# A change to a kernel

A Trainium2 kernel in raw Bass for eight cores. Each change is traced through the code before it is run; then its result is given, and at the end why.

## The inputs

From the reference program:

~~~python
D_MODEL = 1024
BATCH = 8
SEQ = 2048
DEPTH = 2
DEC_BATCH = 128
DEC_SEQ = 1
PAST_LEN = 16384
PAGE_SIZE = 128
N_MIXERS = 2
N_LAYERS_A = (DEPTH + 1) // 2
N_LAYERS_B = DEPTH // 2
D_FF = 2816
CONV_A_WIDTH = 31
CONV_B_WIDTH = 3
RMS_EPS = 1e-6
LN_EPS = 1e-5
FFN_RES_WEIGHT = 0.5
kernel_name = "hybrid_conformer_shortconv_decoder_step"
def setup_inputs(seed: int = 0) -> dict:
    key = jax.random.key(seed)
    ks = iter(jax.random.split(key, 32))
    f32 = jnp.float32
    D = D_MODEL
    def nrm(shape, scale):
        return jax.random.normal(next(ks), shape, f32) * scale
    def gain(shape):
        return 1.0 + 0.02 * jax.random.normal(next(ks), shape, f32)
    return {
        "x_prompt": nrm((BATCH, SEQ, D), 1.0),
        "x_sample": nrm((DEC_BATCH, DEC_SEQ, D), 1.0),
        "state_conv_a": nrm((N_LAYERS_A, DEC_BATCH, CONV_A_WIDTH - 1, D), 1.0),
        "state_conv_b": nrm((N_LAYERS_B, DEC_BATCH, CONV_B_WIDTH - 1, D), 1.0),
        "ffn1_norm": gain((DEPTH, D)),
        "ffn1_w_gate": nrm((DEPTH, D, D_FF), D ** -0.5),
        "ffn1_w_up": nrm((DEPTH, D, D_FF), D ** -0.5),
        "ffn1_w_down": nrm((DEPTH, D_FF, D), D_FF ** -0.5),
        "mix_norm": gain((DEPTH, D)),
        "ffn2_norm": gain((DEPTH, D)),
        "ffn2_w_gate": nrm((DEPTH, D, D_FF), D ** -0.5),
        "ffn2_w_up": nrm((DEPTH, D, D_FF), D ** -0.5),
        "ffn2_w_down": nrm((DEPTH, D_FF, D), D_FF ** -0.5),
        "final_norm": gain((D,)),
        "a_w_pw1": nrm((N_LAYERS_A, D, 2 * D), D ** -0.5),
        "a_b_pw1": nrm((N_LAYERS_A, 2 * D), 0.02),
        "a_w_dw": nrm((N_LAYERS_A, CONV_A_WIDTH, D), CONV_A_WIDTH ** -0.5),
        "a_b_dw": nrm((N_LAYERS_A, D), 0.02),
        "a_ln_g": gain((N_LAYERS_A, D)),
        "a_ln_b": nrm((N_LAYERS_A, D), 0.02),
        "a_w_pw2": nrm((N_LAYERS_A, D, D), D ** -0.5),
        "a_b_pw2": nrm((N_LAYERS_A, D), 0.02),
        "b_w_in": nrm((N_LAYERS_B, D, 3 * D), D ** -0.5),
        "b_w_conv": nrm((N_LAYERS_B, CONV_B_WIDTH, D), CONV_B_WIDTH ** -0.5),
        "b_w_out": nrm((N_LAYERS_B, D, D), D ** -0.5),
    }
~~~

## The kernel

This version passes the check below. Parts that the changes do not touch are left out, as marked.

~~~python
import collections
import contextlib
import numpy as np
import concourse.bass as bass
import concourse.mybir as mybir
from concourse.bass_utils import run_bass_kernel_spmd
F32 = mybir.dt.float32
BF16 = mybir.dt.bfloat16
U8 = mybir.dt.uint8
I16 = mybir.dt.int16
U32 = mybir.dt.uint32
AF = mybir.ActivationFunctionType
# ... lines 13 to 17 left out
SEQ = 2048
NSAMP = 16
TT = SEQ + NSAMP
KC = 8
# ... lines 22 to 24 left out
NT = len(TILES)
# ... lines 26 to 45 left out
C_BDW8 = 416
# ... lines 47 to 49 left out
PH = 8
PW = SEQ // PH
PAIRS = 4
# ... lines 53 to 55 left out
TAPW = 8 * NTAP * 32
# ... lines 57 to 60 left out
DG_SLOTS = 4
NSLOT = 6
SLOT_ELEMS = 2048
HB_W = 2080
O_X = 0
O_XN = O_X + KC * TT * 4
O_HB = O_XN + KC * TT * 2
O_WR = O_HB + KC * HB_W * 2
O_CONST = O_WR + NSLOT * SLOT_ELEMS * 2
O_SEL = O_CONST + NCONST * 4
O_ONES = O_SEL + 64
O_ST = O_ONES + 256
O_RS = O_ST + 4096
O_SQ = O_RS + 4096
O_S = O_SQ + 8192
O_CB = O_S
O_DG = O_CB + 16384
# ... lines 78 to 98 left out
NORM_AFTER_UPDATE = {2: 1, 3: 2, 6: 3, 9: 4, 10: 5, 13: 6}
NORM_GAIN = [C_FFN1N[0], C_MIXN[0], C_FFN2N[0], C_FFN1N[1], C_MIXN[1], C_FFN2N[1], C_FINN]
# ... lines 101 to 109 stand in the diff
        self.name = name
        self.step = step
# ... lines 112 to 117 left out
    def up(self, *key):
        self.total += self.step
        self.clock[self.by] = self.clock.get(self.by, 0) + self.step
        assert self.value.setdefault(key, self.total) == self.total, (self.name, key)
        self.place[key] = self.clock[self.by]
        return self.handle, self.step
    def at(self, *key):
        return self, self.value.get(key, self.step), self.place.get(key, self.step)
# ... lines 126 to 128 left out
    def new(self, *marks):
        out = []
        for mark in marks:
            if mark is None:
                continue
            sig, value, place = mark
            if self.covered.get(sig.by, 0) < place:
                self.covered[sig.by] = place
                out.append((sig.handle, value))
        return out
    def must(self, mark):
        sig, value, place = mark
        self.covered[sig.by] = max(self.covered.get(sig.by, 0), place)
        return sig.handle, value
# ... lines 143 to 151 left out
    for cp in range(4):
# ... lines 153 to 156 left out
    for half in range(2):
# ... lines 158 to 160 left out
    for cp in range(4):
        for kind in "chb":
# ... lines 163 to 167 left out
class Order:
# ... lines 169 to 187 left out
    def queue_norm(self, n, ti, rest=0):
# ... lines 189 to 222 left out
        bank = self.stat()
# ... lines 224 to 258 left out
        for i, (j, ti) in enumerate(order):
# ... lines 260 to 276 left out
        for ti in range(NT):
# ... lines 278 to 289 left out
    def ffn(self, f, hold=3):
        rate = 4 if f == 1 else 2
        for gi, (j0, n) in enumerate(FFN_GROUPS):
# ... lines 293 to 309 left out
            else:
                yield from self.tiled_final_stage("down", FFN_FIRST_UPDATE[f] + gi, (f, gi))
                for mp in range(4):
# ... lines 313 to 340 stand in the diff
        yield "state_in", 0
        yield "state_in", 1
        for i in range(DG_SLOTS):
            yield "taps", i
        for cp in range(4):
            for it, (cc, ti) in enumerate(FIRST_ORDER if cp == 0 else NORMAL_ORDER):
                c = cp * 2 + cc
                yield from self.need(ti)
                yield "pw1", c, ti, self.bank(), self.bank(), self.st()
                yield from self.pump(3, hold=cp == 0 and it < 3)
# ... lines 351 to 358 stand in the diff
        yield ("nap",)
# ... lines 360 to 366 stand in the diff
            yield "conv", i, b
            if DG_SLOTS <= i + 3 < NITEM:
                yield "taps", i + 3
# ... lines 370 to 425 stand in the diff
                self.nbanks = 6
                for half in range(2):
                    yield "refill", ("zs", half), ("z_relay", PAIRS - 1, half)
            for m in range(KC):
# ... lines 430 to 438 stand in the diff
                    yield from tail_step((ti - 1) * KC + m)
                yield from self.pump(1)
# ... lines 441 to 452 left out
        for ti in range(NT):
# ... lines 454 to 457 left out
        for cp in range(KC // 2):
# ... lines 459 to 493 left out
SLOT, FOLLOWS = ring_slots()
# ... lines 495 to 500 left out
def emit(nc, signals):
    def din(name, shape):
        return nc.dram_tensor(name, list(shape), F32, kind="ExternalInput").ap()
    def dout(name, shape):
        return nc.dram_tensor(name, list(shape), F32, kind="ExternalOutput").ap()
# ... lines 506 to 521 left out
    nap = dout("nap", [D, 30])
    nas = dout("nas", [D, NSAMP * 30])
# ... lines 524 to 529 stand in the diff
    w_down = [w_f1d[0], w_f2d[0], w_f1d[1], w_f2d[1]]
    xsrc = xT.rearrange("(c p) t -> p c t", p=128)
# ... lines 532 to 534 left out
    psum = es.enter_context(nc.psum_tensor("ps", [128, 8, 512], F32))
    def view(off, shape, dt):
        isz = 4 if dt in (F32, U32) else 2
        n = int(np.prod(shape))
        v = arena[:, off:off + n * isz].bitcast(dt)
        if len(shape) == 2:
            return v.rearrange("p (a b) -> p a b", a=shape[0])
        if len(shape) == 3:
            return v.rearrange("p (a b c) -> p a b c", a=shape[0], b=shape[1])
        return v
    X = view(O_X, [KC, TT], F32)
    XN = view(O_XN, [KC, TT], BF16)
    HB = view(O_HB, [KC, HB_W], BF16)
    WR = view(O_WR, [NSLOT, SLOT_ELEMS], BF16)
    CONST = view(O_CONST, [NCONST], F32)
    ONES = view(O_ONES, [128], BF16)
    ST = view(O_ST, [2, 512], F32)
# ... lines 552 to 561 left out
    DG = view(O_DG, [DG_SLOTS, TAPW], BF16)
# ... lines 563 to 580 left out
    SBI = view(O_SB + 2112, [KC, NSAMP * 2], F32)
    TAS = view(O_SB + 3136, [NSAMP], F32)
# ... lines 583 to 592 stand in the diff
        return CONST[:, c0:c0 + n]
    clock = {}
    def signal(by, name, step=1):
        sig = signals.setdefault(name, Signal(by, name, step))
        sig.bind(es.enter_context(nc.semaphore(name)), clock)
        return sig
    def landing(name):
        return signal(name, name, 16)
    consts_in = landing("consts_in")
    taps_cast = [landing("taps_cast%d" % k) for k in range(8)]
    taps_in = [landing("taps_in%d" % s) for s in range(DG_SLOTS)]
    x_in = {(ti, j): landing("x_in%d_%d" % (ti, j)) for ti in range(NT) for j in range(X_PIECES[ti])}
    half_in = [landing("half_in%d" % v) for v in range(2)]
    unit_in = [landing("unit_in%d" % s) for s in range(NSLOT)]
    sa_in = [landing("sa_in%d" % s) for s in range(2)]
# ... lines 608 to 613 stand in the diff
    stored = landing("stored")
    in_summed = signal("pe", "in_summed")
# ... lines 616 to 619 left out
    pw1ed = signal("pe", "pw1ed")
    convolved = signal("pe", "convolved")
# ... lines 622 to 626 left out
    behind = {"products": produced, "down": downed, "pw1": pw1ed, "pw2": pw2ed, "in_proj": projected, "bout": bouted}
# ... lines 628 to 630 left out
    rooted = signal("act", "rooted")
    silued = signal("act", "silued")
# ... lines 633 to 638 stand in the diff
    last_u = signal("act", "last_u")
    tap2_done = signal("act", "tap2_done")
# ... lines 641 to 660 left out
    sample_squared = signal("pool", "sample_squared")
# ... lines 662 to 686 left out
        for upd, after in NORM_AFTER_UPDATE.items():
# ... lines 688 to 691 left out
        t0, w = TILES[ti]
# ... lines 693 to 699 left out
    def root_of(n, ti, bank):
        w = TILES[ti][1]
        return RS[:, 1, 0:w] if split_norm(n, ti) else psum[:, bank, 0:w]
    def norm_ring(n):
        return {0: SQ0, 2: SQA}.get(n, SQF)
    def norm_acc(n, ti):
        if n == 0 and ti == 3:
            return ACCB3
        if n == 2 and ti % 2 == 0:
# ... lines 709 to 725 stand in the diff
        return cpair(i).rearrange("p a (h t) -> p (a h) t", h=2)
    def zs_part(half):
        return WR[:, SLOT["zs", half], :].rearrange("p (c t) -> p c t", c=KC)
    def last_phases(ti):
        t0 = TILES[ti][0]
        return [q for q in range(PH) if t0 <= (q + 1) * PW - 4 < t0 + prompt_part(ti)]
    def v_end(c, ti):
        return v_made.at(c, ti, "samples" if ti == NT - 1 else last_phases(ti)[-1])
# ... lines 734 to 736 left out
        return TILES[ti][1] if ti < NT - 1 else LASTP
    def tensor(e):
# ... lines 739 to 744 stand in the diff
                for x in early[:-1]:
                    e.wait_ge(*x)
                mm = e.matmul(psum[:, b, 0:w], lhs, rhs, start=(k == 0), stop=(k == len(terms) - 1))
                for x in early[-1:]:
                    mm._wait_ge(*x)
            if done is not None:
                mm.then_inc(*done)
        def xn_terms(unit, half, n, ti, first):
# ... lines 753 to 756 left out
        def unit_mark(unit, half=1):
# ... lines 758 to 762 left out
        for what, *a in Order().whole():
# ... lines 764 to 796 left out
            elif what == "down":
# ... lines 798 to 802 left out
                first = [freed.get(b), gated.at(f, j0 + n - 1, ti), unit_mark(ud)]
# ... lines 804 to 814 left out
            elif what == "pw1":
# ... lines 816 to 818 left out
                group(ba, w, xn_terms(ua, c % 2, 1, ti, [unit_mark(ua), freed.get(ba)]), None)
                group(bg, w, xn_terms(ug, c % 2, 1, ti, [unit_mark(ug), freed.get(bg)]), pw1ed.up(c, ti))
                freed[bg] = sigmoided.at(c, ti)
                freed[ba] = v_end(c, ti)
            elif what == "conv":
# ... lines 824 to 830 stand in the diff
                    for j in range(n):
                        for g in range(4):
                            mm = e.matmul(psum[32 * g:32 * g + 32, b, h * PW:(h + 1) * PW], DGW[:, sl * 8 + h * 4 + g, j, :],
                                          V8[:, (2 * cp + h) * 8 + half * 4 + g, VPAD - j:VPAD - j + PW],
                                          start=(j == 0), stop=(j == n - 1), tile_position=(0, 32 * g))
                            if h == 0 and j == 0 and g == 0:
# ... lines 837 to 843 stand in the diff
                s1b, s2b = ln_banks(q)
                early = new(*((freed.get(s1b), freed.get(s2b)) if c == 0 else ()), sel_set.at(0), ln_squared.at(i))
                for x in early:
                    e.wait_ge(*x)
                for bk, mv, c_first in ((s1b, CBB, 1), (s2b, CQ, 0)):
                    if bk == s1b and c % 2 == 0:
                        continue
                    cols = half_cols(mv[:, i % 4, :])
                    for h in range(2):
                        for g in range(4):
                            mm = e.matmul(psum[32 * g:32 * g + 32, bk, 0:PW], SEL, cols[:, h, :], start=(c == c_first and h == 0),
                                          stop=(c == KC - 1 and h == 1), tile_position=(0, 32 * g))
                mm.then_inc(*ln_summed.up(i))
                if c == KC - 1:
                    freed[s1b] = z_centred.at(i - 1)
                    freed[s2b] = z_scaled.at(i - 1)
# ... lines 860 to 866 stand in the diff
                ti, m, b = a
# ... lines 868 to 876 stand in the diff
                freed[b] = updated.at(PW2_UPDATE, m, ti)
            elif what == "in_proj":
                kind, c, ti, b = a
                unit = ("bin", kind, c // 2)
                group(b, TILES[ti][1], xn_terms(unit, c % 2, 4, ti, [unit_mark(unit), freed.get(b)]), projected.up(kind, c, ti))
                if kind == "c":
                    freed[b] = c_copied.at(c, ti)
                elif kind == "h":
# ... lines 885 to 887 left out
            elif what == "bout":
                m, ti, b = a
                t0, w = TILES[ti]
                unit = ("bout", m // 2)
                wv = slot_view(unit)
                first = [freed.get(b), y_made.at(KC - 1, ti, "tile" if ti < NT - 1 else "samples"), unit_mark(unit)]
# ... lines 894 to 896 left out
    def scalar(e):
        waits = Waits()
        new, must = waits.new, waits.must
# ... lines 900 to 907 left out
        for what, *a in Order().whole():
# ... lines 909 to 918 left out
            elif what == "square":
# ... lines 920 to 936 left out
                if m >= 3 and on_pool(n, ti, m - 3):
                    c = m - 3
                    e.activation(out=X[:, c, t0:t0 + w], in_=X[:, c, t0:t0 + w], func=AF.Copy, scale=ccol(NORM_GAIN[n] + c))._wait_ge(
                        *must(squared.at(n, ti, c))).then_inc(*gained.up(c))
            elif what == "norm_root":
# ... lines 942 to 945 left out
                e.activation(out=RS[:, 0, 0:w], in_=psum[:, bank, 0:w], func=AF.Ln, scale=1.0 / D, bias=ccol(C_EPS_RMS))._wait_ge(
# ... lines 947 to 949 left out
                e.activation(out=root_of(n, ti, bank), in_=RS[:, 0, 0:w], func=AF.Exp, scale=-0.5)._wait_ge(
# ... lines 951 to 959 left out
            elif what == "gate":
# ... lines 961 to 964 left out
                e.activation(out=ST[:, s, 0:w], in_=psum[:, bg, 0:w], func=AF.Silu)._wait_ge(
                    *must(produced.at(f, j, ti))).then_inc(*silued.up(f, j, ti))
                st_freed[s] = gated.at(f, j, ti)
            elif what == "pw1":
# ... lines 969 to 972 left out
                e.activation(out=ST[:, s, 0:w], in_=psum[:, bg, 0:w], func=AF.Sigmoid, bias=ccol(C_BPW1 + 8 + c), scale=1.0)._wait_ge(
                    *must(pw1ed.at(c, ti))).then_inc(*sigmoided.up(c, ti))
                st_freed[s] = v_end(c, ti)
            elif what == "sample_conv":
                (c,) = a
                sl = c % 2
                e.activation(out=SO[:, :, 0:29], in_=SA[:, sl, :, 1:30], func=AF.Copy)._wait_ge(
                    *must(sample_conved.at(c, 1))).then_inc(*state_shifted.up(c, 0))
                e.activation(out=SO[:, :, 29], in_=VS[:, c, :], func=AF.Copy)._wait_ge(
                    *must(v_made.at(c, NT - 1, "samples"))).then_inc(*state_shifted.up(c, 1))
            elif what == "conv_start":
                for x in new(st_freed[0], st_freed[1], squares_read):
# ... lines 985 to 998 stand in the diff
                    e.wait_ge(*x)
                e.activation(out=MV[:, 0, 0:w], in_=psum[:, s1b, 0:w], func=AF.Square, scale=1.0 / D)._wait_ge(
                    *must(sample_summed.at(a[0][1]) if key == "samples" else ln_summed.at(key * KC + KC - 1))).then_inc(*mean_squared.up(key))
                sample_mean_read = variance.at(key)
            elif what in ("ln_root", "sample_root"):
                key, w, s2b = (a[0], PW, ln_banks(a[0])[1]) if what == "ln_root" else ("samples", NSAMP, a[0][1])
                for x in new(roots_free):
                    e.wait_ge(*x)
                e.activation(out=RS[:, 0, 0:w], in_=MV[:, 1, 0:w], func=AF.Ln, scale=1.0, bias=ccol(C_EPS_LN))._wait_ge(
                    *must(variance.at(key))).then_inc(*logged.up("ln", key))
                e.activation(out=psum[:, s2b, 0:w], in_=RS[:, 0, 0:w], func=AF.Exp, scale=-0.5)._wait_ge(
                    *must(logged.at("ln", key))).then_inc(*rooted.up("ln", key))
                roots_free = rooted.at("ln", key)
            elif what == "z_silu":
                (i0,) = a
# ... lines 1014 to 1020 stand in the diff
                        e.activation(out=zs_part(half)[:, c, :], in_=half_cols(cslot(i))[:, h, :], func=AF.Silu,
                                     bias=ccol(C_LNB8 + c * 2 + half), scale=ccol(C_LNG8 + c * 2 + half))._wait_ge(
                            *must(z_scaled.at(i0))).then_inc(*ln_silued.up(i, h))
            elif what == "sample_norm":
                e.activation(out=XN[:, :, SEQ:SEQ + NSAMP], in_=CSB, func=AF.Silu)._wait_ge(
                    *must(sample_normed.at(3))).then_inc(*ln_silued.up("samples"))
            elif what == "a_end":
                st_freed = [ln_silued.at(20, 1), ln_silued.at(21, 1)]
                after_a = sample_mean_read
            elif what == "u":
# ... lines 1031 to 1034 left out
                e.activation(out=ST[:, s, 0:w], in_=psum[:, bc, 0:w], func=AF.Copy)._wait_ge(
                    *must(projected.at("c", c, ti))).then_inc(*c_copied.up(c, ti))
                st_freed[s] = u_made.at(c, ti, "tile" if ti < NT - 1 else "samples")
            elif what == "u_states":
# ... lines 1039 to 1041 left out
                e.activation(out=UBL[:, c, :], in_=UR[:, c % 2, PW * (PH - 1) - 1:SEQ:PW], func=AF.Copy)._wait_ge(
                    *must(u_made.at(c, NT - 1, "tile"))).then_inc(*last_u.up(c, 0))
                e.activation(out=SBO4[:, c, :, 0], in_=SBI4[:, c, :, 1], func=AF.Copy)
                e.activation(out=SBO4[:, c, :, 1], in_=US[:, c, :], func=AF.Copy)._wait_ge(
                    *must(u_made.at(c, NT - 1, "samples"))).then_inc(*last_u.up(c, 1))
            elif what == "short_conv":
# ... lines 1048 to 1055 left out
                e.activation(out=t_of(c), in_=UR[:, c % 2, :], func=AF.Copy, scale=WCB[:, c, 2:3])._wait_ge(
# ... lines 1057 to 1059 left out
                e.activation(out=TAS, in_=US[:, c, :], func=AF.Copy, scale=WCB[:, c, 2:3])._wait_ge(
                    *must(u_made.at(c, NT - 1, "samples"))).then_inc(*tap2_done.up(c, 1))
    def vector(e):
        waits = Waits()
        new, must = waits.new, waits.must
        squares_read = None
        mean_read = None
        e.memset(ONES, 1.0).then_inc(*ones_set.up(0))
        for what, *a in Order().whole():
# ... lines 1069 to 1081 left out
            elif what == "gate":
# ... lines 1083 to 1085 left out
                e.tensor_tensor(out=HB[:, jj, t0:t0 + w], in0=ST[:, s, 0:w], in1=psum[:, bu, 0:w], op=ALU.mult)._wait_ge(
                    *must(silued.at(f, j, ti))).then_inc(*gated.up(f, j, ti))
            elif what == "down":
# ... lines 1089 to 1093 left out
                e.scalar_tensor_tensor(out=X[:, m, t0:t0 + w], in0=psum[:, b, 0:w], scalar=0.5, in1=X[:, m, t0:t0 + w],
                                       op0=ALU.mult, op1=ALU.add)._wait_ge(
# ... lines 1096 to 1101 left out
            elif what == "pw1":
# ... lines 1103 to 1107 left out
                e.scalar_tensor_tensor(out=VST[:, c % 4, t0:t0 + wp], in0=psum[:, ba, 0:wp], scalar=ccol(C_BPW1 + c),
                                       in1=ST[:, s, 0:wp], op0=ALU.add, op1=ALU.mult)._wait_ge(
                    *must(sigmoided.at(c, ti))).then_inc(*v_made.up(c, ti, "tile"))
                for q in last_phases(ti):
                    o = (q + 1) * PW - 4 - t0
                    e.scalar_tensor_tensor(out=VLAST[:, c, :, q], in0=psum[:, ba, o:o + 4], scalar=ccol(C_BPW1 + c),
                                           in1=ST[:, s, o:o + 4], op0=ALU.add, op1=ALU.mult).then_inc(*v_made.up(c, ti, q))
                if ti == NT - 1:
                    e.scalar_tensor_tensor(out=VS[:, c, :], in0=psum[:, ba, wp:wp + NSAMP], scalar=ccol(C_BPW1 + c),
                                           in1=ST[:, s, wp:wp + NSAMP], op0=ALU.add, op1=ALU.mult).then_inc(*v_made.up(c, ti, "samples"))
            elif what == "sample_conv":
                (c,) = a
                sl = c % 2
                for x in new(sa_in[sl].at(c), nas_out.at(c - 1) if c else None):
                    e.wait_ge(*x)
                e.tensor_tensor(out=SO[:, :, :], in0=SA[:, sl], in1=WDW[:, c, 0:30].unsqueeze(1).broadcast_to([128, NSAMP, 30]),
                                op=ALU.mult).then_inc(*sample_conved.up(c, 0))
                e.tensor_reduce(out=TA_S, in_=SO[:, :, :], axis=AX.X, op=ALU.add)._wait_ge(
                    *must(sample_conved.at(c, 0))).then_inc(*sample_conved.up(c, 1))
                e.scalar_tensor_tensor(out=TB_S, in0=VS[:, c, :], scalar=WDW[:, c, 30:31], in1=TA_S, op0=ALU.mult, op1=ALU.add)._wait_ge(
                    *must(sample_conved.at(c, 1))).then_inc(*sample_conved.up(c, 2))
                e.tensor_scalar(out=CSB[:, c, :], in0=TB_S, scalar1=ccol(C_BDW + c), scalar2=None, op0=ALU.add)._wait_ge(
                    *must(sample_conved.at(c, 2))).then_inc(*sample_conved.up(c, 3))
# ... lines 1131 to 1136 stand in the diff
                                       op0=ALU.mult, op1=ALU.subtract)._wait_ge(*must(mean_squared.at(key))).then_inc(*variance.up(key))
            elif what == "z_mean":
                (i,) = a
                s1b = ln_banks(CONV_ITEMS[i][0])[0]
                e.scalar_tensor_tensor(out=pair_quarters(i), in0=psum[:, s1b:s1b + 1, 0:PW].broadcast_to([128, 4, PW]), scalar=-1.0 / D,
                                       in1=pair_quarters(i), op0=ALU.mult, op1=ALU.add).then_inc(*z_centred.up(i))
            elif what == "z_root":
# ... lines 1144 to 1150 left out
            elif what == "sample_norm":
                (banks,) = a
                bc = [128, KC, NSAMP]
                e.scalar_tensor_tensor(out=CSB, in0=psum[:, banks[0]:banks[0] + 1, 0:NSAMP].broadcast_to(bc), scalar=-1.0 / D, in1=CSB,
                                       op0=ALU.mult, op1=ALU.add)._wait_ge(*must(rooted.at("ln", "samples"))).then_inc(*sample_normed.up(0))
                e.tensor_tensor(out=CSB, in0=CSB, in1=psum[:, banks[1]:banks[1] + 1, 0:NSAMP].broadcast_to(bc), op=ALU.mult)._wait_ge(
# ... lines 1157 to 1159 left out
                e.tensor_tensor(out=CSB, in0=CSB, in1=CONST[:, C_LNB:C_LNB + KC].unsqueeze(2).broadcast_to(bc), op=ALU.add)._wait_ge(
                    *must(sample_normed.at(2))).then_inc(*sample_normed.up(3))
            elif what == "pw2_update":
# ... lines 1163 to 1166 left out
                e.scalar_tensor_tensor(out=X[:, m, t0:t0 + w], in0=psum[:, b, 0:w], scalar=ccol(C_BPW2 + m), in1=X[:, m, t0:t0 + w],
                                       op0=ALU.add, op1=ALU.add)._wait_ge(*must(pw2ed.at(ti, m))).then_inc(*updated.up(PW2_UPDATE, m, ti))
            elif what == "u":
# ... lines 1170 to 1175 left out
                e.tensor_tensor(out=UR[:, ub, t0:t0 + wp], in0=ST[:, s, 0:wp], in1=psum[:, bh, 0:wp], op=ALU.mult)._wait_ge(
                    *must(projected.at("h", c, ti))).then_inc(*u_made.up(c, ti, "tile"))
                if ti == NT - 1:
                    for x in new(sb_in.at(0)):
                        e.wait_ge(*x)
                    e.tensor_tensor(out=US[:, c, :], in0=ST[:, s, wp:wp + NSAMP], in1=psum[:, bh, wp:wp + NSAMP],
                                    op=ALU.mult).then_inc(*u_made.up(c, ti, "samples"))
            elif what == "short_conv":
# ... lines 1184 to 1188 left out
                e.scalar_tensor_tensor(out=TR[:, PW:SEQ], in0=u[:, 0:SEQ - PW], scalar=WCB[:, c, 1:2], in1=TR[:, PW:SEQ],
                                       op0=ALU.mult, op1=ALU.add)._wait_ge(*must(tap2_done.at(c, 0)))
                e.scalar_tensor_tensor(out=TR[:, 1:PW], in0=u[:, (PH - 1) * PW:PH * PW - 1], scalar=WCB[:, c, 1:2], in1=TR[:, 1:PW],
                                       op0=ALU.mult, op1=ALU.add).then_inc(*short_conved.up(c, "tap1"))
                e.scalar_tensor_tensor(out=TR4[:, 0:2, 1:PW], in0=u4[:, PH - 2:PH, 0:PW - 1], scalar=WCB[:, c, 0:1], in1=TR4[:, 0:2, 1:PW],
                                       op0=ALU.mult, op1=ALU.add)._wait_ge(*must(short_conved.at(c, "tap1")))
                e.scalar_tensor_tensor(out=TR[:, 2 * PW:SEQ], in0=u[:, 0:SEQ - 2 * PW], scalar=WCB[:, c, 0:1], in1=TR[:, 2 * PW:SEQ],
                                       op0=ALU.mult, op1=ALU.add).then_inc(*short_conved.up(c))
                e.scalar_tensor_tensor(out=TBS, in0=SBI4[:, c, :, 1], scalar=WCB[:, c, 1:2], in1=TAS, op0=ALU.mult, op1=ALU.add)._wait_ge(
                    *must(tap2_done.at(c, 1))).then_inc(*sample_short.up(c, 0))
                e.scalar_tensor_tensor(out=TSS[:, c, :], in0=SBI4[:, c, :, 0], scalar=WCB[:, c, 0:1], in1=TBS, op0=ALU.mult,
                                       op1=ALU.add)._wait_ge(*must(sample_short.at(c, 0))).then_inc(*sample_short.up(c, 1))
# ... lines 1201 to 1213 left out
            elif what == "bout":
# ... lines 1215 to 1218 left out
                e.tensor_tensor(out=X[:, m, t0:t0 + w], in0=psum[:, b, 0:w], in1=X[:, m, t0:t0 + w], op=ALU.add)._wait_ge(
                    *must(bouted.at(m, ti))).then_inc(*updated.up(BOUT_UPDATE, m, ti))
    def gpsimd(e):
        waits = Waits()
        new = waits.new
# ... lines 1224 to 1226 left out
        ln_read = [None] * 4
        def load_unit(u):
            if u[0] == "zs":
                return
            e.dma_start(out=slot_view(u), in_=unit_source(u)).then_inc(*unit_in[SLOT[u]].up(u))
        for x in new(x_in[0, 0].at(0)):
            e.wait_ge(*x)
        for half in range(2):
# ... lines 1235 to 1240 left out
        for ti in range(2, NT):
# ... lines 1242 to 1244 left out
        for what, *a in Order().whole():
            if what == "square":
# ... lines 1247 to 1256 left out
                last = m == (KC - 3 if split_norm(n, ti) else KC - 1)
# ... lines 1258 to 1265 left out
                e.tensor_tensor(out=out[:, 0:w], in0=other[:, 0:w], in1=mine[:, 0:w], op=ALU.add).then_inc(*added.up(n, ti, m))
# ... lines 1267 to 1277 left out
                n, ti, bank = a
                acc_read[norm_acc(n, ti) is not ACCB] = norm_summed.at(n, ti)
# ... lines 1280 to 1288 stand in the diff
                            in_=wtaps[4 * k:4 * k + 4].rearrange("i p m -> (i p) m")).then_inc(*taps_cast[k].up(0))
# ... lines 1290 to 1296 stand in the diff
                e.tensor_tensor(out=CQ[:, r, :], in0=cslot(i), in1=cslot(i), op=ALU.mult).then_inc(*ln_squared.up(i))
                ln_read[r] = ln_summed.at(i)
            elif what == "sample_squares":
# ... lines 1300 to 1302 left out
                e.tensor_tensor(out=CQ_S, in0=CSB, in1=CSB, op=ALU.mult).then_inc(*sample_squared.up(0))
    def sync(e):
        waits = Waits()
        new = waits.new
        load_x(e, 0)
        e.dma_start(out=CONST, in_=consts).then_inc(*consts_in.up(0))
        for what, *a in Order().whole():
# ... lines 1310 to 1312 left out
            elif what == "pw1":
                c, ti, ba, bg, s = a
                rows = slice(c * 128, (c + 1) * 128)
                if c == KC - 1 and ti == NT - 2:
                    for x in new(v_made.at(c, ti, "tile")):
                        e.wait_ge(*x)
                    e.dma_start(out=vb[rows, 0:HEAD], in_=VST[:, c % 4, 0:HEAD]).then_inc(*relay_head.up(0))
                if ti == NT - 1:
                    t0 = HEAD if c == KC - 1 else 0
# ... lines 1322 to 1331 stand in the diff
                q, half = a
# ... lines 1333 to 1343 stand in the diff
                    e.wait_ge(*x)
                e.dma_start(out=nas[c * 128:(c + 1) * 128, :], in_=SO.rearrange("p s k -> p (s k)")).then_inc(*nas_out.up(c))
# ... lines 1346 to 1350 left out
            elif what == "relay_in":
                (c,) = a
                vbc = vb[c * 128:(c + 1) * 128, :].rearrange("(g r) (q t) -> q r g t", g=8, q=PH)
                for q in range(PH):
                    for x in new(relay_head.at(0) if c == KC - 1 and q * PW < HEAD else relay_out[c].at(0)):
                        e.wait_ge(*x)
                    e.dma_start(out=V8[16 * q:16 * q + 16, c * 8:c * 8 + 8, VPAD:VW], in_=vbc[q]).then_inc(*relay_in[c].up(q))
# ... lines 1358 to 1418 left out
def _pack_taps(inp):
# ... lines 1420 to 1423 left out
    for i, (pair, _) in enumerate(CONV_ITEMS):
        cp, half = conv_part(i)
# ... lines 1426 to 1439 left out
def _run(inp, trace=False):
# ... lines 1441 to 1445 left out
    taps = _pack_taps(inp)
# ... lines 1447 to 1457 left out
    for b in range(NCORES):
        sl = slice(b * NSAMP, (b + 1) * NSAMP)
# ... lines 1460 to 1471 left out
def kernel(**inputs):
# ... lines 1473 to 1480 left out
    for b, r in enumerate(res.results):
        sl = slice(b * NSAMP, (b + 1) * NSAMP)
# ... lines 1483 to 1490 left out
~~~

## The check

Each version is built for the chip and then run in the instruction-level simulator with its race detector on. The run must end, and the outputs must be finite and agree with the reference within bounds. A version can fail by a data race, a semaphore race, a deadlock, NaN or inf, wrong values, a read of memory that it has not written, or a refusal by the build. The simulator fills memory that was never written with NaN and refuses most reads of bytes that still belong to an earlier tile. The race detector takes semaphore waits and drains, with what follows from them, as order. Queue order serves between TensorE's matmuls and transposes, except in the row-tile case below; on another engine it does not order a compute instruction's write after an earlier compute instruction's read, whatever the distance. It also counts as data races, when nothing orders them, two engines on one PSUM bank and 32-partition quadrant, reads included; two matmuls from different row tiles of one tiling mode into one bank and quadrant; and two Pool instructions in which different Q7 cores both read or both write the same 16 partitions, the cores being counted from each operand's start partition. A wait on an engine's compute instruction covers its earlier compute instructions. Most reads of SBUF or PSUM bytes last written under another tensor's name are refused, padding included.

## Change 1, to the kernel above

~~~diff
--- before.py
+++ after.py
@@ -101,9 +101,13 @@
 FINAL = 6
 CONV_ITEMS = [(q, k) for q in range(PAIRS) for k in range(KC)]
 NITEM = len(CONV_ITEMS)
+FIRST_PARTS = [(0, 0), (0, 1), (1, 0), (1, 1), (2, 0), (3, 0), (2, 1), (3, 1)]
+RING = 14
+LAG = 3
+EARLY_TAPS = 8
 def conv_part(i):
     q, k = CONV_ITEMS[i]
-    return (k // 2, k % 2) if q == 0 else (k % 4, k // 4)
+    return FIRST_PARTS[k] if q == 0 else (k % 4, k // 4)
 class Signal:
     def __init__(self, by, name, step=1):
         self.by = by
@@ -313,28 +317,25 @@
                     yield "refill", (f, "down", j0, mp), ("down", f, gi, KC - 1, NT - 1)
     def ln_vector(self, q, c):
         i0 = q * KC
-        if c == 2:
+        if c == 3:
+            yield "ln_root", q
             yield "z_mean", i0
-        elif c == 3:
+        elif c == 4:
             yield "z_mean", i0 + 2
             yield "z_root", i0
-        elif c == 4:
+        elif c == 5:
             yield "z_root", i0 + 2
-        elif c in (5, 7):
-            yield "z_mean", i0 + (4 if c == 5 else 6)
         elif c in (6, 8):
-            yield "z_root", i0 + (4 if c == 6 else 6)
+            yield "z_mean", i0 + (4 if c == 6 else 6)
+        elif c in (7, 9):
+            yield "z_root", i0 + (4 if c == 7 else 6)
     def ln_scalar(self, q, c):
-        if c == 2:
-            yield "ln_root", q
-        elif c in (3, 4, 6, 8):
-            yield "z_silu", q * KC + {3: 0, 4: 2, 6: 4, 8: 6}[c]
+        if c in (4, 5, 7, 9):
+            yield "z_silu", q * KC + {4: 0, 5: 2, 7: 4, 9: 6}[c]
     def z_relay(self, q, c):
-        if c == 6 and q > 0:
+        if c == (8 if q == 0 else 6):
             yield "z_relay", q, 0
-        elif c == 9:
-            if q == 0:
-                yield "z_relay", q, 0
+        elif c == 10:
             yield "z_relay", q, 1
     def mixer_a(self):
         yield ("a_start",)
@@ -351,8 +352,8 @@
                 if ti == NT - 1:
                     if c == KC - 1:
                         yield "relay_in", c
-                    yield "sample_conv", c
                     if c < KC - 1:
+                        yield "sample_conv", c
                         yield "relay_in", c
             yield "refill", ("pw1", "a", cp), ("pw1", c, NT - 1)
             yield "refill", ("pw1", "g", cp), ("pw1", c, NT - 1)
@@ -360,7 +361,7 @@
         self.nbanks = 4
         self.next_bank = 0
         yield ("conv_start",)
-        pw2_at = {20: 0, 21: 1, 22: 2, 23: 3, 25: 4, 27: 5, 29: 6, 31: 7}
+        pw2_at = {22: 0, 23: 1, 24: 2, 25: 3, 27: 4, 28: 5, 30: 6, 31: 7}
         update = None
         for i, (q, c) in enumerate(CONV_ITEMS):
             b = self.bank()
@@ -370,56 +371,53 @@
             if update is not None:
                 yield update
                 update = None
-            lq, lc = (q - 1, c) if c >= 2 else (q - 2, c + KC)
+            lq, lc = (q - 1, c) if c >= LAG else (q - 2, c + KC)
             if lq >= 0:
                 yield from self.ln_vector(lq, lc)
-            if i == 1:
+            if i == 4:
                 yield ("sample_squares",)
-            elif i == 5:
+            elif i == 8:
                 sb = self.bank(), self.bank()
                 yield "sample_sum", sb
                 yield "sample_mean_square", sb
                 yield "sample_var", sb
                 yield "sample_root", sb
-            elif i == 6:
+            elif i == 9:
                 yield "sample_norm", sb
             yield "evict", i, b
             yield "ln_square", i
+            if i == 2:
+                yield "sample_conv", KC - 1
             if lq >= 0:
                 yield from self.ln_scalar(lq, lc)
                 yield from self.z_relay(lq, lc)
-            if i >= 2:
-                yield "ln_sum", i - 2
-            if c == 1 and q > 0:
+            if i >= LAG:
+                yield "ln_sum", i - LAG
+            if c == LAG - 1 and q > 0:
                 yield "ln_mean_square", q - 1
                 yield "ln_var", q - 1
             if i in pw2_at:
                 b2 = self.bank()
                 yield "pw2", 0, pw2_at[i], b2
                 update = "pw2_update", 0, pw2_at[i], b2
-        tail_ln = {3: 2, 4: 3, 6: 4, 7: 5, 8: 6, 9: 7, 10: 8}
         def tail_step(k):
-            if k == 0:
-                yield from self.ln_vector(PAIRS - 2, 8)
-                yield from self.ln_scalar(PAIRS - 2, 8)
-                yield "z_relay", PAIRS - 2, 1
-                yield "ln_sum", NITEM - 2
-            elif k == 1:
+            if k < 2:
+                yield from self.ln_vector(PAIRS - 2, 8 + k)
+                yield from self.ln_scalar(PAIRS - 2, 8 + k)
+                if k == 1:
+                    yield "z_relay", PAIRS - 2, 1
+                yield "ln_sum", NITEM - LAG + k
+            elif k == 2:
                 yield "ln_sum", NITEM - 1
                 yield "ln_mean_square", PAIRS - 1
                 yield "ln_var", PAIRS - 1
-                yield from self.ln_scalar(PAIRS - 1, 2)
-            elif k in tail_ln:
-                yield from self.ln_vector(PAIRS - 1, tail_ln[k])
-                if k > 3:
-                    yield from self.ln_scalar(PAIRS - 1, tail_ln[k])
-                if k == 6:
-                    yield "z_relay", PAIRS - 1, 0
-                elif k == 10:
-                    yield "z_relay", PAIRS - 1, 1
+            elif k < 10:
+                yield from self.ln_vector(PAIRS - 1, k)
+                yield from self.ln_scalar(PAIRS - 1, k)
+                if k in (5, 9):
+                    yield "z_relay", PAIRS - 1, k // 9
         yield update
         sums = {(2, 3): 0, (3, 2): 1, (4, 1): 2, (4, 7): 3}
-        tail_squares = {3: (0, 1), 4: (2, 3), 5: (4,), 6: (5, 6), 7: (7,)}
         nxt = NORM_AFTER_UPDATE[PW2_UPDATE]
         for ti in range(1, NT):
             if ti == 3:
@@ -430,9 +428,14 @@
                 b = self.bank()
                 yield "pw2", ti, m, b
                 yield "pw2_update", ti, m, b
-                todo = [(ti, m)]
                 if ti == 1:
-                    todo = [(0, c) for c in range(KC)] if m == 0 else [(1, c) for c in tail_squares.get(m, ())]
+                    todo = [(0, 2 * (m - 4)), (0, 2 * (m - 4) + 1)] if m >= 4 else []
+                elif ti == 2:
+                    todo = [(1, m)]
+                elif ti == 3:
+                    todo = [(2 + (2 * m + i) // KC, (2 * m + i) % KC) for i in range(2)] if m < KC - 1 else [(3, 6), (3, 7)]
+                else:
+                    todo = [(ti, m)]
                 for tt, c in todo:
                     yield "square", nxt, tt, c
                 if ti < 3:
@@ -524,6 +527,7 @@
     nbp = dout("nbp", [D, 2])
     nbs = dout("nbs", [D, NSAMP * 2])
     vb = nc.dram_tensor("vb", [D, SEQ], BF16, kind="Internal").ap()
+    zb = nc.dram_tensor("zb", [PAIRS * 2, 128, KC * PW], BF16, kind="Internal").ap()
     tb = nc.dram_tensor("tb", [NITEM, 128, TAPW], BF16, kind="Internal").ap()
     w_gate = [w_f1g[0], w_f2g[0], w_f1g[1], w_f2g[1]]
     w_up = [w_f1u[0], w_f2u[0], w_f1u[1], w_f2u[1]]
@@ -583,10 +587,10 @@
     TBS = view(O_SB + 3200, [NSAMP], F32)
     SBI4 = SBI.rearrange("p c (s k) -> p c s k", k=2)
     SBO4 = SBO.rearrange("p c (s k) -> p c s k", k=2)
-    C4 = view(O_SQ, [2, 512], F32)
     CBB = XN[:, 0:4, 1536:2048]
     CQ = XN[:, 4:8, 1536:2048]
-    MV = view(O_SQ + 4096, [2, 512], F32)
+    MV = view(O_SQ + 6144, [2, PW], F32)
+    C4 = view(O_RS + 2048, [4, 512], F32)
     WDW = CONST[:, C_WDW:C_WDW + KC * CA_W].rearrange("p (c k) -> p c k", c=KC)
     WCB = CONST[:, C_WCB:C_WCB + KC * CB_W].rearrange("p (c k) -> p c k", c=KC)
     def ccol(c0, n=1):
@@ -608,6 +612,7 @@
     sb_in = landing("sb_in")
     relay_out = [landing("relay_out%d" % c) for c in range(KC)]
     relay_head = landing("relay_head")
+    z_out = [[landing("z_out%d_%d" % (q, half)) for half in range(2)] for q in range(PAIRS)]
     z_in = [[landing("z_in%d_%d" % (q, half)) for half in range(2)] for q in range(PAIRS)]
     relay_in = [landing("relay_in%d" % c) for c in range(KC)]
     nas_out = landing("nas_out")
@@ -633,6 +638,7 @@
     sigmoided = signal("act", "sigmoided")
     state_shifted = signal("act", "state_shifted")
     evicted = signal("act", "evicted")
+    evicted_too = signal("dve", "evicted_too")
     mean_squared = signal("act", "mean_squared")
     ln_silued = signal("act", "ln_silued")
     c_copied = signal("act", "c_copied")
@@ -709,17 +715,27 @@
             return ACCB0
         return ACCB
     def cslot(i):
-        s_ = i % 12
+        s_ = i % RING
         if s_ < 8:
             return CB[:, s_, :]
         return ST[:, s_ - 8, :] if s_ < 10 else C4[:, s_ - 10, :]
     def cpair(i):
-        s_ = i % 12
+        s_ = i % RING
         if s_ < 8:
             return CB[:, s_:s_ + 2, :]
-        return ST if s_ == 8 else C4
+        return ST if s_ == 8 else C4[:, s_ - 10:s_ - 8, :]
     def ln_banks(q):
         return (6, 7) if q % 2 == 0 else (4, 5)
+    def on_vector(i, h):
+        return i % 2 == 1 and h == 1
+    def evicted_all(i):
+        return [evicted.at(i, 0), evicted_too.at(i) if on_vector(i, 1) else evicted.at(i, 1)]
+    def evict_bias(i, h):
+        cp, half = conv_part(i)
+        return ccol(C_BDW8 + (2 * cp + h) * 2 + half)
+    def slot_free(i):
+        return [relay_head.at(0) if i == 6 else None, relay_out[4 + i // 2].at(0) if i < 8 else None,
+                ln_silued.at(i - RING, 1) if i >= RING else None]
     def half_cols(cols):
         return cols.rearrange("p (h t) -> p h t", h=2)
     def pair_quarters(i):
@@ -739,6 +755,7 @@
         waits = Waits()
         new = waits.new
         freed = {}
+        freed_too = {}
         def group(b, w, terms, done):
             for k, (lhs, rhs, marks) in enumerate(terms):
                 early = new(*marks)
@@ -824,7 +841,7 @@
                 i, b = a
                 cp, half = conv_part(i)
                 sl, n = i % DG_SLOTS, JTAPS[CONV_ITEMS[i][0]]
-                early = new(freed.get(b), taps_in[sl].at(i), relay_in[2 * cp].at(PH - 1), relay_in[2 * cp + 1].at(PH - 1))
+                early = new(freed.get(b), freed_too.get(b), taps_in[sl].at(i), relay_in[2 * cp].at(PH - 1), relay_in[2 * cp + 1].at(PH - 1))
                 for x in early[:-1]:
                     e.wait_ge(*x)
                 for h in range(2):
@@ -837,7 +854,7 @@
                                 for x in early[-1:]:
                                     mm._wait_ge(*x)
                 mm.then_inc(*convolved.up(i))
-                freed[b] = evicted.at(i, 1)
+                freed[b], freed_too[b] = evicted_all(i)
             elif what == "ln_sum":
                 (i,) = a
                 q, c = CONV_ITEMS[i]
@@ -860,7 +877,7 @@
             elif what == "sample_sum":
                 (banks,) = a
                 for bk, mv in zip(banks, (CBB_S, CQ_S)):
-                    group(bk, NSAMP, [(ONES, mv[:, c, :], [sample_squared.at(0), freed.get(bk)] if c == 0 else []) for c in range(KC)],
+                    group(bk, NSAMP, [(ONES, mv[:, c, :], [sample_squared.at(0), freed.get(bk), freed_too.get(bk)] if c == 0 else []) for c in range(KC)],
                           sample_summed.up(bk))
                     freed[bk] = sample_normed.at(1)
             elif what == "pw2":
@@ -868,9 +885,9 @@
                 t0, w = TILES[ti]
                 unit = ("pw2", m // 2)
                 wv = slot_view(unit)
-                first = [freed.get(b)]
+                first = [freed.get(b), freed_too.get(b)]
                 for q in PW2_NEEDS[ti]:
-                    first += [ln_silued.at("samples")] if q == PAIRS else [z_in[q][0].at(7), z_in[q][1].at(7)]
+                    first += [ln_silued.at("samples")] if q == PAIRS else [z_in[q][0].at(1), z_in[q][1].at(1)]
                 first += [unit_mark(unit)]
                 group(b, w, [(wv[:, k, m % 2 * 128:m % 2 * 128 + 128], XN[:, k, t0:t0 + w], first if k == 0 else [])
                              for k in range(KC)], pw2ed.up(ti, m))
@@ -985,14 +1002,12 @@
                     e.wait_ge(*x)
             elif what == "evict":
                 i, b = a
-                for x in new(relay_head.at(0) if i == 6 else None, relay_out[4 + i // 2].at(0) if i < 8 else None,
-                             ln_silued.at(i - 12, 1) if i >= 12 else None):
-                    e.wait_ge(*x)
-                cp, half = conv_part(i)
+                for x in new(*slot_free(i)):
+                    e.wait_ge(*x)
                 for h in range(2):
-                    e.activation(out=half_cols(cslot(i))[:, h, :], in_=psum[:, b, h * PW:(h + 1) * PW], func=AF.Identity,
-                                 bias=ccol(C_BDW8 + (2 * cp + h) * 2 + half), scale=1.0)._wait_ge(
-                        *must(convolved.at(i))).then_inc(*evicted.up(i, h))
+                    if not on_vector(i, h):
+                        e.activation(out=half_cols(cslot(i))[:, h, :], in_=psum[:, b, h * PW:(h + 1) * PW], func=AF.Identity,
+                                     bias=evict_bias(i, h), scale=1.0)._wait_ge(*must(convolved.at(i))).then_inc(*evicted.up(i, h))
             elif what in ("ln_mean_square", "sample_mean_square"):
                 key, w, s1b = (a[0], PW, ln_banks(a[0])[0]) if what == "ln_mean_square" else ("samples", NSAMP, a[0][0])
                 for x in new(sample_mean_read):
@@ -1014,7 +1029,7 @@
                 for i in (i0, i0 + 1):
                     q = CONV_ITEMS[i][0]
                     cp, half = conv_part(i)
-                    for x in new(z_in[q - 1][half].at(7) if q else pw1ed.at(KC - 1, NT - 1)):
+                    for x in new(z_out[q - 1][half].at(0) if q else pw1ed.at(KC - 1, NT - 1)):
                         e.wait_ge(*x)
                     for h in range(2):
                         c = 2 * cp + h
@@ -1131,6 +1146,14 @@
             elif what == "conv_start":
                 for x in new(squares_read):
                     e.wait_ge(*x)
+            elif what == "evict":
+                i, b = a
+                for h in range(2):
+                    if on_vector(i, h):
+                        for x in new(*slot_free(i)):
+                            e.wait_ge(*x)
+                        e.tensor_scalar(out=half_cols(cslot(i))[:, h, :], in0=psum[:, b, h * PW:(h + 1) * PW], scalar1=evict_bias(i, h),
+                                        scalar2=None, op0=ALU.add)._wait_ge(*must(convolved.at(i))).then_inc(*evicted_too.up(i))
             elif what in ("ln_var", "sample_var"):
                 key, w, s2b = (a[0], PW, ln_banks(a[0])[1]) if what == "ln_var" else ("samples", NSAMP, a[0][1])
                 e.scalar_tensor_tensor(out=MV[:, 1, 0:w], in0=psum[:, s2b, 0:w], scalar=1.0 / D, in1=MV[:, 0, 0:w],
@@ -1280,9 +1303,15 @@
             elif what == "refill":
                 unit, last = a
                 if unit in FOLLOWS:
-                    for x in new(z_in[last[1]][last[2]].at(7) if unit[0] == "zs" else behind[last[0]].at(*last[1:])):
+                    for x in new(z_out[last[1]][last[2]].at(0) if unit[0] == "zs" else behind[last[0]].at(*last[1:])):
                         e.wait_ge(*x)
                     load_unit(FOLLOWS[unit])
+            elif what == "taps" and a[0] < EARLY_TAPS:
+                (i,) = a
+                sl = i % DG_SLOTS
+                for x in new(taps_cast[i // 4].at(0), convolved.at(i - DG_SLOTS) if i >= DG_SLOTS else None):
+                    e.wait_ge(*x)
+                e.dma_start(out=DG[:, sl, :], in_=tb[i]).then_inc(*taps_in[sl].up(i))
             elif what == "cast_taps":
                 (k,) = a
                 e.dma_start(out=tb[4 * k:4 * k + 4].rearrange("i p m -> (i p) m"),
@@ -1290,7 +1319,7 @@
             elif what == "ln_square":
                 (i,) = a
                 r = i % 4
-                for x in new(evicted.at(i, 1), ln_read[r]):
+                for x in new(*evicted_all(i), ln_read[r]):
                     e.wait_ge(*x)
                 if i % 2 == 1:
                     e.tensor_tensor(out=CBB[:, r, :], in0=cslot(i - 1), in1=cslot(i), op=ALU.add)
@@ -1322,10 +1351,10 @@
                     for x in new(v_made.at(c, ti, "tile"), v_zeroed.at(0)):
                         e.wait_ge(*x)
                     e.dma_start(out=vb[rows, t0:], in_=VST[:, c % 4, t0:]).then_inc(*relay_out[c].up(0))
-            elif what == "taps":
+            elif what == "taps" and a[0] >= EARLY_TAPS:
                 (i,) = a
                 sl = i % DG_SLOTS
-                for x in new(taps_cast[i // 4].at(0), convolved.at(i - DG_SLOTS) if i >= DG_SLOTS else None):
+                for x in new(taps_cast[i // 4].at(0), convolved.at(i - DG_SLOTS)):
                     e.wait_ge(*x)
                 e.dma_start(out=DG[:, sl, :], in_=tb[i]).then_inc(*taps_in[sl].up(i))
             elif what == "z_relay":
@@ -1333,11 +1362,14 @@
                 last = [i for i in range(NITEM) if CONV_ITEMS[i][0] == q and conv_part(i)[1] == half][-1]
                 for x in new(ln_silued.at(last, 1)):
                     e.wait_ge(*x)
-                for g in range(4):
-                    for ph in range(2):
-                        p0, t0 = 32 * g + 16 * ph, (2 * q + ph) * PW
-                        e.dma_start(out=XN[half * 64 + g * 16:half * 64 + g * 16 + 16, :, t0:t0 + PW],
-                                    in_=zs_part(half)[p0:p0 + 16]).then_inc(*z_in[q][half].up(2 * g + ph))
+                e.dma_start(out=zb[2 * q + half], in_=WR[:, SLOT["zs", half], :]).then_inc(*z_out[q][half].up(0))
+                by_channel = zb[2 * q + half].rearrange("(g ph r) n -> ph g r n", g=4, ph=2)
+                for x in new(z_out[q][half].at(0)):
+                    e.wait_ge(*x)
+                for ph in range(2):
+                    t0 = (2 * q + ph) * PW
+                    e.dma_start(out=XN[half * 64:half * 64 + 64, :, t0:t0 + PW],
+                                in_=by_channel[ph].rearrange("g r (c t) -> g r c t", c=KC)).then_inc(*z_in[q][half].up(ph))
             elif what == "sample_conv":
                 (c,) = a
                 for x in new(state_shifted.at(c, 1)):
~~~

### Trace

Step 1. The hunks, in order.
- Constants: `FIRST_PARTS`, `RING = 14`, `LAG = 3`, `EARLY_TAPS = 8`; `conv_part` for pair 0 uses a table.
- `ln_vector`, `ln_scalar`, `z_relay`: steps move one later, and `ln_root` moves into `ln_vector`.
- `mixer_a`: `sample_conv` of c=7 moves to i==2; `pw2_at` shifts; lag 3; sample steps shift by 3; tail and squares are re-timed.
- `zb` in DRAM; `C4` becomes [4,512] at O_RS+2048; `MV` becomes [2,PW] at O_SQ+6144.
- `z_out` semaphores, and `evicted_too` on DVE.
- `cslot`/`cpair` modulo 14; `on_vector`, `evicted_all`, `evict_bias`, `slot_free`.
- PE: `freed_too`. ACT and DVE: eviction split.
- Pool: refill waits `z_out`; the first 8 tap loads move to Pool. SP: the other tap loads, and z relay through `zb`.

Step 2. Does the new C4 fit? `view(O_RS + 2048, [4, 512], F32)` is 8192 bytes, O_RS+2048 to O_RS+10240. O_RS is 4096 long, so C4 covers RS row 1 (2048 bytes) and O_SQ+0 to +6144. MV starts at O_SQ+6144 and takes 2*256*4 = 2048 bytes, ending at O_SQ+8192 = O_S. No overlap and no growth. RS row 0 (`RS[:, 0, 0:w]`, PW=256) serves `ln_root`; row 1 is used by `root_of` only where `split_norm`. C4's first writer is eviction 10. Old C4 already occupied SQ and followed `conv_start`'s `squares_read`. Row 1 would be read by whatever applies a split norm before conv; norm 1 is applied before pw1, whose matmuls precede the convolutions, so any such readers of it are ordered ahead of `convolved`. After mixer A, norm 2 roots could write RS row 1 or squares could write SQ while C4 still holds z.

Step 3. When are C4 slots last used? Ring slots are i%14: 10..13 hold i = 10–13 and 24–27. Items 28–31 use slots 0–3; i=22,23 use slots 8,9 = ST; 14–21 use CB. ACT's `a_end` sets `st_freed = [ln_silued.at(20, 1), ln_silued.at(21, 1)]`. Under 12, items 20 and 21 were slots 8, 9. Under 14 the ST items are 8, 9, 22, 23. Is the wait stale? ST's next users are `gate` of FFN, whose ACT Silu writes ST. ln_silued at 20/21 is ACT's own, and z_silu(22) is earlier in ACT's order. But a race detector orders ACT's write after ACT's earlier read of the same engine only by a wait or a drain. The old z reader of ST after 22, 23 is ACT z_silu on i0=22 (reads `cslot`). The write by `gate` waits `must(produced)`, which follows norm work, which follows pw2 with z_in of pair 2, which follows `z_out`, which follows `ln_silued.at(last,1)` for pair 2. Thus `produced` of FFN2 transitively covers z_silu(22): pw2 of ti=2 needs z of pair 2.

Step 4. Is that transitivity sound? Item 23 is (2,7), `conv_part` (3,1), the last of pair 2 half 1. SP waits `ln_silued.at(23,1)`, then stores zb, waits `z_out`, loads, z_in to PE pw2, `pw2ed`, `updated`, squares, norm, XN, products, `produced`. PE issues pw2 of tile 2, with its waits on z_in of pair 2, ahead of these products, so the chain closes. Other ST readers of items 22, 23: Pool's ln_square (covered through `ln_summed`, ahead of z_mean), DVE z_mean/z_root (ahead of z_silu by `z_scaled`). It closes even with the stale pair.

Step 5. Next, SQ and RS re-use by norm 3 squares (`nxt`). `norm_ring(n)` returns SQA for n=2 and `norm_acc` has ACCB0 for n==2, ti even. NORM_AFTER_UPDATE maps 6 to 3 and 3 to 2; PW2_UPDATE belongs to one of them, and n==2's special SQA suggests n=2 is the norm after mixer A. Where SQA and ACCB0 lie is left out. Squares for tile 0 now begin at ti=1, m=4: later than before (m==0). In the old code the squares at m==0 overlapped C4's live items 22,23, so SQA avoided SQ. Old ring slots 10, 11 held 22, 23; new C4 holds 24–27, live until z_silu(26), yielded with `ln_scalar(3,5)` at k=5. The tail steps in ti=1 run k=m per `tail_step((ti - 1) * KC + m)`, and the squares of (0,0),(0,1) come at m=4.

Step 6. Could SQA overlap C4 or MV? The SQ region was wholly old C4 (4096) plus MV (4096), so a ring used during the tail could not lie there; MV was live until ln_var at k=2 and C4 until later. Its position is left out. If SQA lies in O_S or elsewhere, for example in CB or DG, ring slots in CB matter: new CB items in the tail are 28–31 in slots 0–3 where old held 24–31 in slots 0–7. New CB slots 4–7 hold 18–21, all dead earlier. So CB use shrinks at the tail, and nothing new is exposed there. RS row 1 matters: `root_of` writes it only with `split_norm(n, ti)`, and tile 0's norm follows m=7's squares. `sums` {(2,3):0,...} puts tile 0's sum at ti=2, m=3, k=11, after z_silu(30) at k=9 and z_silu(26). If `norm_root` writes RS row 1, ACT's write follows on the same queue; an ordering chain is needed: `norm_summed`(0) follows squares and `updated`(0), which need z of pair 0. Is there a wait that covers ACT's reads at z_silu(24) and DVE's writes there?Step 7. `norm_root` closes it: the Exp that writes `root_of` waits on a mark that stands in left-out lines, but its input `RS[:, 0, 0:w]` comes from the Ln issued just before on ACT, after z_silu(24). A wait on that Ln covers ACT's earlier instructions. No failure is shown; the part resting on left-out lines stays open.

Step 8. Split eviction. ACT:
`if not on_vector(i, h): e.activation(out=half_cols(cslot(i))[:, h, :], in_=psum[:, b, h * PW:(h + 1) * PW] ...)._wait_ge(*must(convolved.at(i))).then_inc(*evicted.up(i, h))`.
DVE: `e.tensor_scalar(... in0=psum[:, b, h * PW:(h + 1) * PW] ...)._wait_ge(*must(convolved.at(i))).then_inc(*evicted_too.up(i))`.
Take i=0: `on_vector` is false twice, so ACT reads both halves. Take i=1: ACT reads columns 0–255 of bank b, DVE columns 256–511 of the same b. Both are fp32 in one [128, 512] bank of 2048 bytes, across all four quadrants. Is there any order between the two?

Step 9. ACT's waits for i=1 are `slot_free(1)` and `convolved.at(1)`. `slot_free(1)` gives `relay_out[4].at(0)` only. DVE's waits are the same two. Neither side names `evicted.at(1, 0)` or `evicted_too.at(1)`. DVE's preceding work there (`ln_vector` is absent at q=0) waits on nothing that ACT's eviction of item 1 signals, and ACT's next work does not precede it. The first common consumer is Pool's `new(*evicted_all(i), ...)`, which joins both afterwards. So the two reads start together on `convolved` reaching item 1.

Step 10. The Trainium skill's PSUM page states that ScalarE-read with VectorE-read on one bank × quadrant raises the collision error, even at disjoint columns, with wrong data read. The check counts two engines on one bank and quadrant as a data race, reads included. The middle trip i=15 and the last, i=31, repeat it: slot_free adds `ln_silued.at(i - 14, 1)`, again the same for both, with no cross wait. At i=31, `ln_silued.at(17,1)` orders neither eviction after the other.

Step 11. Remaining places. PE's bank reuse waits both marks, `freed[b], freed_too[b]`. A later `freed[b]` write leaves a stale `freed_too[b]`, which is merely an older mark. `tensor_scalar` from PSUM into SBUF fp32 is a legal VectorE form.

Step 12. Could anything hang first? Pool's taps 4 is yielded after conv 1 and waits `convolved.at(0)`; no Pool work needed by conv 0 stands behind it. Taps 0–3 wait only `taps_cast`. SP's `z_relay` waits `ln_silued` and its own `z_out`; PE reaches the convolutions that pair 0's relays need without them; the first pw2 is at i=22, and pair 0's second relay is at i=18. `ln_mean_square` at c==2 follows `ln_sum` of item q*8-1. No cycle shows.

Step 13. z relay: `zb[2*q+half]` is [128, 2048]; "(g ph r)" = 4*2*16, so partition 32g+16ph+r goes to row g*16+r of 64 at phase ph, the same map as the old per-block copies. `z_out` is awaited before the read, so DRAM is written first. The refill wait on `z_out` frees WR once it has been stored.

Step 14. Weighing. The ACT and DVE reads of one PSUM bank at item 1 are unordered on every schedule, and repeat for sixteen odd items; it is met at the start of the convolution. The ST and RS reuse closes or rests on left-out lines. The forecast is a data race, a PSUM bank conflict.

Verdict before the run: it fails with a data race (chance of passing: 4 in 100).

### Result

The version failed with a data race.

~~~text
PsumBankConflict: PSUM bank conflict (core 0): Activation READ(ps) and the earlier DVE READ(ps) both use PSUM bank 1, partitions 0-31, and nothing orders them: the earlier instruction is DVE instruction #454 and engine Activation is only synchronized with DVE instructions through #453.
Prior Instruction I-17185 : DVE TensorScalarPtr wait:S[convolved]>=2 out=[dt.float32@arena_set+44640:[[52896, 128], [1, 256]]] in=[dt.float32@ps_set+768:[[4096, 128], [1, 256]], dt.float32@arena_set+39651:[[52896, 128], [1, 1]]] op0=AluOpType.add reverse0=False op1=AluOpType.bypass reverse1=False apply_transpose=False is_tensor_scalar_addr=False is_scalar_tensor_tensor=False is_tensor_tensor_scan=False negate_second_output=False  update:S[evicted_too]++1
Current Instruction I-15292 : ACT Activation wait:S[convolved]>=2 out=[dt.float32@arena_set+44384:[[52896, 128], [1, 256]]] in=[dt.float32@ps_set+512:[[4096, 128], [1, 256]], dt.float32@arena_set+39649:[[52896, 128], [1, 1]], 1, 0] func=ActivationFunctionType.Identity  update:S[evicted]++1
~~~

## Trying a fix

Steps 8 to 10 found this. The message's earlier DVE TensorScalarPtr (ps_set+768) and current ACT Activation (ps_set+512) are item 1's halves in bank 1, both released by convolved>=2. DVE has to wait for ACT's half; the edit covers all sixteen odd items.

~~~diff
--- before.py
+++ after.py
@@ -1154,5 +1154,5 @@
                             e.wait_ge(*x)
                         e.tensor_scalar(out=half_cols(cslot(i))[:, h, :], in0=psum[:, b, h * PW:(h + 1) * PW], scalar1=evict_bias(i, h),
-                                        scalar2=None, op0=ALU.add)._wait_ge(*must(convolved.at(i))).then_inc(*evicted_too.up(i))
+                                        scalar2=None, op0=ALU.add)._wait_ge(*must(evicted.at(i, 0))).then_inc(*evicted_too.up(i))
             elif what in ("ln_var", "sample_var"):
                 key, w, s2b = (a[0], PW, ln_banks(a[0])[1]) if what == "ln_var" else ("samples", NSAMP, a[0][1])
~~~

ACT signals `evicted.at(i, 0)` after reading its half, and ACT itself waited for `convolved.at(i)`, so DVE follows both the matmuls and the ACT read. PE's two marks still guard bank reuse. ACT's half of an item never waits for DVE's half of that item, so no cycle appears. The remaining risk is a hidden fault in the retimed tail, where the places of SQA, ACCB and the sample buffers are left out. Chance of passing: 66 in 100.

The patched version stopped with an error in the simulator.

~~~text
RuntimeError: Attempt to update semaphore #109 taps_in0 but it's being used by a software dma
~~~

### A second try, on top of the first

The first try's fault no longer shows: the message is no longer the PSUM conflict, but another fault of change 1. It names `taps_in0`, semaphore #109, as already used by a software DMA. Change 1 moved loads with `a[0] < EARLY_TAPS` to Pool, whose DMAs are software-generated, while SP kept the rest. Items 0 and 4 raise `taps_in[0]` from Pool. Item 8, where 8 % 4 = 0, is SP's first load and raises it again by hardware DGE. Slots 1 to 3 repeat this with items 9, 10 and 11. Each issuer therefore needs its own landing semaphore per slot, and `conv` must wait on the one its item used. Four more semaphores keep the eight early loads on Pool; moving them back would undo the change. Of the other printed landings, `z_out` and `z_in` are raised by SP alone, `unit_in` and `taps_cast` by Pool alone.

~~~diff
--- before.py
+++ after.py
@@ -606,4 +606,7 @@
     taps_cast = [landing("taps_cast%d" % k) for k in range(8)]
     taps_in = [landing("taps_in%d" % s) for s in range(DG_SLOTS)]
+    taps_early = [landing("taps_early%d" % s) for s in range(DG_SLOTS)]
+    def taps_landing(i):
+        return (taps_early if i < EARLY_TAPS else taps_in)[i % DG_SLOTS]
     x_in = {(ti, j): landing("x_in%d_%d" % (ti, j)) for ti in range(NT) for j in range(X_PIECES[ti])}
     half_in = [landing("half_in%d" % v) for v in range(2)]
@@ -842,5 +845,5 @@
                 cp, half = conv_part(i)
                 sl, n = i % DG_SLOTS, JTAPS[CONV_ITEMS[i][0]]
-                early = new(freed.get(b), freed_too.get(b), taps_in[sl].at(i), relay_in[2 * cp].at(PH - 1), relay_in[2 * cp + 1].at(PH - 1))
+                early = new(freed.get(b), freed_too.get(b), taps_landing(i).at(i), relay_in[2 * cp].at(PH - 1), relay_in[2 * cp + 1].at(PH - 1))
                 for x in early[:-1]:
                     e.wait_ge(*x)
@@ -1312,5 +1315,5 @@
                 for x in new(taps_cast[i // 4].at(0), convolved.at(i - DG_SLOTS) if i >= DG_SLOTS else None):
                     e.wait_ge(*x)
-                e.dma_start(out=DG[:, sl, :], in_=tb[i]).then_inc(*taps_in[sl].up(i))
+                e.dma_start(out=DG[:, sl, :], in_=tb[i]).then_inc(*taps_early[sl].up(i))
             elif what == "cast_taps":
                 (k,) = a
~~~

Pool raises only `taps_early`, SP only `taps_in`, and PE waits on the one that its item used. Slot reuse stays ordered: item 8's load waits for `convolved.at(4)`, and conv 4 waited for its early landing. The patch adds four semaphores to a total that left-out lines partly set. Most of the convolution and the retimed tail have not yet run, so hidden overlaps there are the larger risk. Chance of passing: 66 in 100.

The patched version passed the check.

The run confirms both patches together, in the simulator only; the patched version was not run on a chip. They cure both faults: the two reads of a bank are ordered, and each tap semaphore has one kind of issuer. The overlap of an odd item's two halves is given up. `a_end` still names items 20 and 21, though ST now last holds 22 and 23; the stale pair does no harm, because ACT's silu of item 28 waits for `z_out[2][1]`, which SP raises only after its wait for `ln_silued.at(23, 1)`, and the chain through pw2 covers them too.

## Why change 1 failed

The deciding rule stands in the check, and the PSUM page of the Trainium skill agrees: two engines that access one bank and 32-partition quadrant with nothing to order them conflict, reads and disjoint columns included. Before the change ACT alone evicted both halves of every item, so no second engine read the bank.

A chip would be harmed where the reads overlap in time, which a common wait makes likely: the page measured ScalarE-read with VectorE-read raising the collision error, with wrong data mostly returned.

The second fault's rule comes from the simulator's refusal: a semaphore that software DMAs raise may not also be raised by a hardware-generated one. Before the change SP issued every tap load, so each slot's semaphore had one issuer.

The trace in hindsight. The real cause of the first failure was reached. Steps 8 to 10 decided it, and the count of sixteen odd items is right.

Step 12 is incomplete: "Taps 0–3 wait only `taps_cast`" holds, but the trace never asked who increments `taps_in`. The run after the first try showed that sharing it between Pool and SP fails by itself.

Three side remarks are false, though the verdict does not rest on them. Step 1 says that the `z_relay` steps move one later: only half 1 does (9 to 10), while half 0 moves from 9 to 8 for pair 0 and stays at 6 for the others. Step 5 speaks of "norm 3 squares": `NORM_GAIN` puts `C_FFN2N[0]`, the norm after mixer A, at index 2. Step 6 says that MV was live until `ln_var` at k=2 and C4 until later, which fits neither version: `ln_root` still reads `MV[:, 1, 0:w]`, at k=1 before the change and k=3 after it, and the old C4's items 22 and 23 were last read at k=0.

Steps 2, 5, 6 and 7 leaned on left-out lines about `split_norm`, SQA and the norm root. The patched version keeps `C4`, `MV` and `RING`, so its pass settles those doubts for the simulator only.

To carry over. When a PSUM eviction is split between ScalarE and VectorE by columns, check that the halves lie in different banks or quadrants, or that one engine waits for the other; a shared wait on the matmul does not order the two reads. When a DMA moves to another issuing engine, check that its semaphore is not raised by both software and hardware DMAs.
